# Attention scores: low-key correction as two half-height matmuls fed by a DMA-copied upper query half, with earlier transpose turns

A Trainium2 kernel in raw Bass, reviewed for correctness before it was run.

## The reference

~~~python
import jax, jax.numpy as jnp
from jax import lax
import numpy as np
D_MODEL = 1024
BATCH = 1
SEQ = 1024
DEPTH = 1
DEC_BATCH = 1
DEC_SEQ = 1024
PAST_LEN = 128
MIX_WIDTH = D_MODEL
ATTN_WIDTH = MIX_WIDTH // 2
POOL_WIDTH = MIX_WIDTH - ATTN_WIDTH
HEAD_DIM = 64
N_HEADS = ATTN_WIDTH // HEAD_DIM
N_KV_HEADS = 2
GQA_GROUP = N_HEADS // N_KV_HEADS
KV_WIDTH = N_KV_HEADS * HEAD_DIM
ROT_PAIRS = HEAD_DIM // 4
ROPE_THETA = 10000.0
GRID_W = 64
Q_BLOCK = 128
POOL_WINDOWS = (2, 4, 8, 16)
N_POOL_GROUPS = len(POOL_WINDOWS)
POOL_GROUP_W = POOL_WIDTH // N_POOL_GROUPS
IN_WIDTH = ATTN_WIDTH + 2 * KV_WIDTH + POOL_WIDTH
N_EXPERTS = 16
CAPACITY_FACTOR = 2
D_FF = 2048
LN_EPS = 1e-5
RMS_EPS = 1e-6
ALPHA = (2.0 * DEPTH) ** 0.25
BETA = (8.0 * DEPTH) ** -0.25
kernel_name = "hybrid_attn_pool_ec_moe_encoder"
def layer_norm(x, g, b):
    xf = x.astype(jnp.float32)
    mu = jnp.mean(xf, axis=-1, keepdims=True)
    var = jnp.mean(jnp.square(xf - mu), axis=-1, keepdims=True)
    return ((xf - mu) * lax.rsqrt(var + LN_EPS) * g.astype(jnp.float32) + b.astype(jnp.float32)).astype(x.dtype)
def rms_norm(x, g):
    xf = x.astype(jnp.float32)
    return (xf * lax.rsqrt(jnp.mean(xf * xf, axis=-1, keepdims=True) + RMS_EPS) * g.astype(jnp.float32)).astype(x.dtype)
def rope_half(u, cos, sin):
    u1, u2 = jnp.split(u, 2, axis=-1)
    return jnp.concatenate([u1 * cos - u2 * sin, u2 * cos + u1 * sin], axis=-1)
def axial_tables(seq_len, dtype):
    rows = seq_len // GRID_W
    row = jnp.repeat(jnp.arange(rows), GRID_W).astype(jnp.float32)
    col = jnp.tile(jnp.arange(GRID_W), rows).astype(jnp.float32)
    inv_freq = ROPE_THETA ** (-jnp.arange(ROT_PAIRS, dtype=jnp.float32) / ROT_PAIRS)
    ang_r = row[:, None] * inv_freq[None, :]
    ang_c = col[:, None] * inv_freq[None, :]
    tabs = [jnp.cos(ang_r), jnp.sin(ang_r), jnp.cos(ang_c), jnp.sin(ang_c)]
    return [t[:, None, :].astype(dtype) for t in tabs]
def axial_rope(x, tabs):
    cos_r, sin_r, cos_c, sin_c = tabs
    xr, xc = jnp.split(x, 2, axis=-1)
    return jnp.concatenate([rope_half(xr, cos_r, sin_r), rope_half(xc, cos_c, sin_c)], axis=-1)
def block_attention(q, k, v):
    B, S = q.shape[0], q.shape[1]
    nblk = S // Q_BLOCK
    scale = HEAD_DIM ** -0.5
    qb = q.reshape(B, nblk, Q_BLOCK, N_KV_HEADS, GQA_GROUP, HEAD_DIM).transpose(1, 0, 2, 3, 4, 5)
    def one_block(qblk):
        s = jnp.einsum('bqhgd,bkhd->bhgqk', qblk, k).astype(jnp.float32) * scale
        p = jax.nn.softmax(s, axis=-1)
        return jnp.einsum('bhgqk,bkhd->bqhgd', p.astype(v.dtype), v)
    ob = lax.map(one_block, qb)
    return ob.transpose(1, 0, 2, 3, 4, 5).reshape(B, S, N_HEADS * HEAD_DIM)
def pool_mixer(u, w_pool, pool_scale):
    B, S, _ = u.shape
    ug = u.reshape(B, S, N_POOL_GROUPS, POOL_GROUP_W)
    cs = jnp.cumsum(ug.astype(jnp.float32), axis=1)
    cs = jnp.concatenate([jnp.zeros((B, 1, N_POOL_GROUPS, POOL_GROUP_W), jnp.float32), cs], axis=1)
    t = jnp.arange(S)
    outs = []
    for g, w in enumerate(POOL_WINDOWS):
        lo = jnp.clip(t - w // 2, 0, S)
        hi = jnp.clip(t - w // 2 + w, 0, S)
        csg = cs[:, :, g, :]
        win_sum = jnp.take(csg, hi, axis=1) - jnp.take(csg, lo, axis=1)
        cnt = (hi - lo).astype(jnp.float32)[None, :, None]
        outs.append(win_sum / cnt - ug[:, :, g, :].astype(jnp.float32))
    m = jnp.stack(outs, axis=2).astype(u.dtype)
    y = jnp.einsum('bsgc,gcd->bsgd', m, w_pool).reshape(B, S, POOL_WIDTH)
    return y * pool_scale
def token_mixer(x, w_in, q_norm_g, k_norm_g, w_pool, pool_scale, w_out):
    B, S, _ = x.shape
    proj = x @ w_in
    q = proj[..., :ATTN_WIDTH].reshape(B, S, N_HEADS, HEAD_DIM)
    k = proj[..., ATTN_WIDTH:ATTN_WIDTH + KV_WIDTH].reshape(B, S, N_KV_HEADS, HEAD_DIM)
    v = proj[..., ATTN_WIDTH + KV_WIDTH:ATTN_WIDTH + 2 * KV_WIDTH].reshape(B, S, N_KV_HEADS, HEAD_DIM)
    u = proj[..., ATTN_WIDTH + 2 * KV_WIDTH:]
    tabs = axial_tables(S, x.dtype)
    q = axial_rope(rms_norm(q, q_norm_g), tabs)
    k = axial_rope(rms_norm(k, k_norm_g), tabs)
    attn = block_attention(q, k, v)
    pool = pool_mixer(u, w_pool, pool_scale)
    return jnp.concatenate([attn, pool], axis=-1) @ w_out
def expert_choice_ffn(x, w_router, w_gate, w_up, w_down):
    B, S, D = x.shape
    n_tok = B * S
    cap = (CAPACITY_FACTOR * n_tok) // N_EXPERTS
    tok = x.reshape(n_tok, D)
    aff = jax.nn.softmax((tok @ w_router).astype(jnp.float32), axis=-1)
    gate, idx = lax.top_k(aff.T, cap)
    xe = jnp.take(tok, idx, axis=0)
    h = jax.nn.silu(jnp.einsum('ecd,edf->ecf', xe, w_gate)) * jnp.einsum('ecd,edf->ecf', xe, w_up)
    ye = jnp.einsum('ecf,efd->ecd', h, w_down) * gate[..., None].astype(x.dtype)
    out = jnp.zeros_like(tok).at[idx.reshape(-1)].add(ye.reshape(-1, D))
    return out.reshape(B, S, D)
def trunk(x, ln_in_g, ln_in_b, w_in, q_norm_g, k_norm_g, w_pool, pool_scale, w_out,
          ln1_g, ln1_b, w_router, w_gate, w_up, w_down, ln2_g, ln2_b):
    x = layer_norm(x, ln_in_g, ln_in_b)
    for l in range(DEPTH):
        mix = token_mixer(x, w_in[l], q_norm_g[l], k_norm_g[l], w_pool[l], pool_scale[l], w_out[l])
        x = layer_norm(ALPHA * x + mix, ln1_g[l], ln1_b[l])
        ff = expert_choice_ffn(x, w_router[l], w_gate[l], w_up[l], w_down[l])
        x = layer_norm(ALPHA * x + ff, ln2_g[l], ln2_b[l])
    return x
def setup_inputs(seed: int = 0) -> dict:
    key = jax.random.key(seed)
    ks = jax.random.split(key, 20)
    f32 = jnp.float32
    nrm = lambda k, shape, s: jax.random.normal(k, shape, f32) * s
    return {
        "x_prompt": jax.random.normal(ks[0], (BATCH, SEQ, D_MODEL), f32),
        "x_sample": jax.random.normal(ks[1], (DEC_BATCH, DEC_SEQ, D_MODEL), f32),
        "ln_in_g": 1.0 + nrm(ks[2], (D_MODEL,), 0.02),
        "ln_in_b": nrm(ks[3], (D_MODEL,), 0.02),
        "w_in": nrm(ks[4], (DEPTH, D_MODEL, IN_WIDTH), D_MODEL ** -0.5),
        "q_norm_g": 1.0 + nrm(ks[5], (DEPTH, HEAD_DIM), 0.02),
        "k_norm_g": 1.0 + nrm(ks[6], (DEPTH, HEAD_DIM), 0.02),
        "w_pool": nrm(ks[7], (DEPTH, N_POOL_GROUPS, POOL_GROUP_W, POOL_GROUP_W), POOL_GROUP_W ** -0.5),
        "pool_scale": 1.0 + nrm(ks[8], (DEPTH, POOL_WIDTH), 0.02),
        "w_out": nrm(ks[9], (DEPTH, MIX_WIDTH, D_MODEL), BETA * MIX_WIDTH ** -0.5),
        "ln1_g": 1.0 + nrm(ks[10], (DEPTH, D_MODEL), 0.02),
        "ln1_b": nrm(ks[11], (DEPTH, D_MODEL), 0.02),
        "w_router": nrm(ks[12], (DEPTH, D_MODEL, N_EXPERTS), D_MODEL ** -0.5),
        "w_gate": nrm(ks[13], (DEPTH, N_EXPERTS, D_MODEL, D_FF), D_MODEL ** -0.5),
        "w_up": nrm(ks[14], (DEPTH, N_EXPERTS, D_MODEL, D_FF), D_MODEL ** -0.5),
        "w_down": nrm(ks[15], (DEPTH, N_EXPERTS, D_FF, D_MODEL), BETA * D_FF ** -0.5),
        "ln2_g": 1.0 + nrm(ks[16], (DEPTH, D_MODEL), 0.02),
        "ln2_b": nrm(ks[17], (DEPTH, D_MODEL), 0.02),
    }
def reference(x_prompt, x_sample, ln_in_g, ln_in_b, w_in, q_norm_g, k_norm_g, w_pool, pool_scale,
              w_out, ln1_g, ln1_b, w_router, w_gate, w_up, w_down, ln2_g, ln2_b):
    y_prompt = trunk(x_prompt, ln_in_g, ln_in_b, w_in, q_norm_g, k_norm_g, w_pool, pool_scale, w_out,
                     ln1_g, ln1_b, w_router, w_gate, w_up, w_down, ln2_g, ln2_b)
    y_sample = trunk(x_sample, ln_in_g, ln_in_b, w_in, q_norm_g, k_norm_g, w_pool, pool_scale, w_out,
                     ln1_g, ln1_b, w_router, w_gate, w_up, w_down, ln2_g, ln2_b)
    return (y_prompt, y_sample)
_drawn_inputs = setup_inputs
def setup_inputs(seed=0):
    import zlib
    import numpy as np
    out = dict(_drawn_inputs(seed))
    spreads = {}
    factors = {'ln_in_b': 2.867,
     'q_norm_g': 8.0,
     'k_norm_g': 8.0,
     'pool_scale': 7.677,
     'ln1_g': 2.688,
     'ln1_b': 2.755,
     'ln2_g': 2.855,
     'ln2_b': 2.874}
    for name, (base, spread) in spreads.items():
        noise = np.random.default_rng([zlib.crc32(name.encode()), seed]).standard_normal(out[name].shape)
        drawn = base * np.exp(spread * noise) if base else spread * noise
        out[name] = __import__('jax').numpy.asarray(drawn.astype(out[name].dtype))
    for name, factor in factors.items():
        out[name] = (out[name] * factor).astype(out[name].dtype)
    return out
~~~

## The kernel before

This version passed the check below.

Parts that the change does not touch are left out, as marked.

~~~python
import numpy as np
from contextlib import ExitStack
import concourse.bass as bass
from concourse import mybir
def encoder_layer(nc, x, ln_in_g, ln_in_b, w_in, qk_gain, w_pool, pool_scale, w_out, ln1_g, ln1_b, w_router,
                  w_gate, w_up, w_down, ln2_g, ln2_b, rope_cos, rope_sin, pool_edge, eye, flip, out):
    f32, f32r, u32 = mybir.dt.float32, mybir.dt.float32r, mybir.dt.uint32
    ALU, ACT, AX = mybir.AluOpType, mybir.ActivationFunctionType, mybir.AxisListType
    P = 128
    TOK, D = x.shape
    GROUPS = 2
    SEQ = TOK // GROUPS
    KD = D // P
    HD = 64
    HEADS, KVH = 8, 2
    AW, KVW = HEADS * HD, KVH * HD
    QKW = AW + KVW
    QKVW = AW + 2 * KVW
    WINDOWS = (2, 4, 8, 16)
    PAD = max(WINDOWS) // 2
    NW = len(WINDOWS)
    E, _, F = w_gate.shape
    KF = F // P
    CAP = 2 * SEQ // E
    LN_EPS, RMS_EPS, ALPHA = 1e-5, 1e-6, 2.0 ** 0.25
    TILES = TOK // P
    GT = SEQ // P
    def dram(name, shape, dt=f32):
        return nc.dram_tensor(name, shape, dt, kind="Internal").ap()
    xln_d = dram("xln_d", (TOK, D))
    KVC = AW // KVH + 2 * HD
# ... lines 32 to 38 left out
    with ctx:
        def sem(name):
            return ctx.enter_context(nc.semaphore(name))
        def alloc(stack):
            return lambda name, shape, dt=f32: stack.enter_context(nc.sbuf_tensor(name, shape, dt))
        def palloc(stack):
            return lambda name, shape, dt=f32: stack.enter_context(nc.psum_tensor(name, shape, dt))
        def at(eng, value):
            return value if isinstance(value, int) else eng.snap(value)
        def steps(eng, n, body):
            body(0, True, False)
            with eng.Fori(1, n - 1) as i:
# ... lines 51 to 62 left out
        QC = AW // KVH
        W_RING = 3
        early = sb("early", [P, max(GT * (QC + 2 * HD), W_RING * D)])
        q_raw = early[:, 0:GT * QC].rearrange("p (t c) -> p t c", c=QC)
        k_raw = early[:, GT * QC:GT * (QC + HD)].rearrange("p (t c) -> p t c", c=HD)
        v_raw = early[:, GT * (QC + HD):GT * (QC + 2 * HD)].rearrange("p (t c) -> p t c", c=HD)
        wo_raw = early[:, 0:W_RING * D].rearrange("p (k c) -> p k c", c=D)
        ident_r = sb("ident_r", [P, P], f32r)
        sa = ExitStack()
        sb, pb = alloc(sa), palloc(sa)
        PAIRS = TILES // 2
        win_h = sb("win_h", [P, KD, w_in.shape[1]], f32r)
        win_l = sb("win_l", [P, KD, w_in.shape[1]], f32r)
        RAW = 6
        W_EARLY = 2
        W_COLS = w_in.shape[1]
# ... lines 79 to 96 left out
        ps_kv = pb("ps_kv", [P, 512])
        ps_u = [pb(f"ps_u{i}", [P, 2, 2 * P]) for i in range(2)]
        sa.close()
        keep = ExitStack()
        sb = alloc(keep)
        SLOTS = KVH * GROUPS
        QH = HEADS // KVH
        PAIR_H = QH // 2
        mix_at = sb("mix_at", [P, KVH, PAIR_H, TOK])
        mix_pl = sb("mix_pl", [P, NW, TOK])
        sB = ExitStack()
        sb, pb = alloc(sB), palloc(sB)
        QB = 2 * P
        NQB = QH * SEQ // QB
        kd_h = sb("kd_h", [P, GT, P], f32r)
        kd_l = sb("kd_l", [P, GT, P], f32r)
        kt_h = sb("kt_h", [P, 2 * SEQ], f32r)
        kt_l = sb("kt_l", [P, 2 * SEQ], f32r)
        v_hl = sb("v_hl", [P, GT, P], f32r)
        q_hl = sb("q_hl", [P, 2, GT, P], f32r)
        qt_hl = sb("qt_hl", [P, 2, SEQ], f32r)
        prob = sb("prob", [P, 2, SEQ])
        pt_h = sb("pt_h", [P, 2, GT, QB], f32r)
        pt_l = sb("pt_l", [P, 2, GT, QB], f32r)
        o_hl = sb("o_hl", [P, 2, QB])
        at_tok = sb("at_tok", [P, GT, 2 * HD])
        nmax = sb("nmax", [P, 2])
        rsum = sb("rsum", [P, 2 * GT])
        rinv = sb("rinv", [P, 2 * GT])
        ident2 = sb("ident2", [P, HD])
        upad = sb("upad", [P, SEQ + 2 * PAD])
        win_a = sb("win_a", [P, SEQ + 2 * PAD])
        win_b = sb("win_b", [P, SEQ + 2 * PAD])
        edge_t = sb("edge_t", [P, NW, 2, PAD])
        wp_sb = sb("wp_sb", [P, NW, P])
        psc = sb("psc", [P, NW])
        ps_s = [pb(f"ps_s{i}", [P, SEQ]) for i in range(2)]
        ps_t = [pb(f"ps_t{i}", [P, 4, P]) for i in range(2)]
        ps_pv = pb("ps_pv", [P, 512])
        ps_m = pb("ps_m", [P, 4, P])
        sB.close()
        sc = ExitStack()
        sb, pb = alloc(sc), palloc(sc)
        KM = w_out.shape[0] // P
# ... lines 141 to 166 left out
        RING = 4
        CHUNK = KD * 2 * P
# ... lines 169 to 178 left out
        FB = 2 * P
        sg = sb("sg", [P, GROUPS, FB])
        hf = sb("hf", [P, 2, GROUPS, FB])
        LN_SLOTS = 8
        LN_QUARTER = TILES // 4
# ... lines 184 to 194 left out
        HALF = SEQ // 2
        GOFF = E
        HT = HALF // P
        ROWS = GROUPS * 2 * E
# ... lines 199 to 237 left out
        FBLK = F // FB
        KC = KD // 2
        NUP = 2 * FBLK
        NCHUNK = NUP + KF // 2
        GU = 3 * FBLK
        W_ROUND = 16 * (2 * NUP + KF // 2) // RING
        XR = GROUPS * KD // 4
        LN_STATS = {2: (0, 1, 2), 3: (3, 4, 5), 4: (6, 7)}
        LN_CENTRE = {5: (0, 1, 2), 6: (3, 4), 7: (5, 6, 7)}
        LN_SCALE = {5: (0, 1), 6: (2, 3), 7: (4, 5), 8: (6,), 9: (7,), 11: (8,), 12: (9, 10), 13: (11, 12),
                    14: (13, 14), 15: (15,)}
        def x_bank(n, start):
            if not start:
                return ps_x[:, :, :]
            return ps_y[n // 2][:, (n % 2) * 512:(n % 2 + 1) * 512].rearrange("p (k t) -> p k t", t=P)
        def used(e, c):
            if c < NUP:
                return gu_done, GU * e + 3 * (c // 2) + (3 if c % 2 else 1)
            return dn_done, (KF // 2) * e + (c - NUP) + 1
        def landed(e, c):
            return W_ROUND * e + 16 * (2 * (c // RING) + 2 if c < NUP else 2 * (NUP // RING) + (c - NUP) // RING + 1)
        stage_over = sem("stage_over")
        ident_ready = sem("ident_ready")
        b_const, q_in, k_in, v_in = sem("b_const"), sem("q_in"), sem("k_in"), sem("v_in")
        k_hi, k_split, v_hi, v_split = sem("k_hi"), sem("k_split"), sem("v_hi"), sem("v_split")
        q_split = sem("q_split")
        s_done, max_ready, exp_ready, t_done = sem("s_done"), sem("max_ready"), sem("exp_ready"), sem("t_done")
        pt_hi, pt_lo, pv_done, o_ready = sem("pt_hi"), sem("pt_lo"), sem("pv_done"), sem("o_ready")
        m_full, m_free = sem("m_full"), sem("m_free")
        kt_full, kt_free = sem("kt_full"), sem("kt_free")
        u_in, m_ready, pm_done, pl_ready = sem("u_in"), sem("m_ready"), sem("pm_done"), sem("pl_ready")
        def stage_end(eng, n):
            eng.drain().then_inc(stage_over, 1)
            eng.wait_ge(stage_over, 5 * n)
        NSTEP = QH * GT
        k_turn_at = {7: (0, 0), 9: (0, 1), 23: (1, 0), 25: (1, 1)}
        q_turn_at = {3: 0, 5: 1}
        def before_step(t, last):
            found = []
            if t in k_turn_at and not last:
                found.append(("K", *k_turn_at[t]))
            if t < NSTEP and t % GT in q_turn_at and not (last and t // GT + 1 == QH):
                found.append(("Q", (t // GT + 1) % QH, q_turn_at[t % GT]))
            return found
        def after_step(t, start):
            pv = t // 2 - 1 if t % 2 == 0 else None
            add = (t - 3) // 2 if t % 2 == 1 else None
            back = (t - 4) // 2 if t % 2 == 0 else None
            if back is not None and (back // (NQB // QH)) % 2 == 0:
                back = None
            return tuple(None if b is not None and (b < 0 and start or b >= NQB) else b for b in (pv, add, back))
        def turns_of(last):
            found = []
            for t in range(NSTEP + (3 if last else 0)):
                found += before_step(t, last)
                _, add, back = after_step(t, False)
                found += [("add", add)] if add is not None else []
                found += [("back", back)] if back is not None else []
            return {what: n for n, what in enumerate(found)}
        turn_mid, turn_last = turns_of(False), turns_of(True)
        TURNS = len(turn_mid)
        first_turns = [("Q", 0, 0), ("Q", 0, 1)]
        TURN0 = len(first_turns) - 3
        def turn_no(s, last, what):
            return TURNS * s + TURN0 + (turn_last if last else turn_mid)[what]
        def q_turn(s, first, last, h):
            if h == 0:
                return len(first_turns) - 1 if first else turn_no(s - 1, False, ("Q", 0, 1))
            return turn_no(s, last, ("Q", h, 1))
        gain_in, eye_in, rope_in = sem("gain_in"), sem("eye_in"), sem("rope_in")
        x_in = [sem(f"x_in{i}") for i in range(2)]
# ... lines 309 to 324 left out
        def _(sp):
# ... lines 326 to 345 left out
            def load_k(s, first):
                rows = bass.ds(at(sp, s * SEQ), SEQ)
                if not first:
                    sp.wait_ge(k_split, 2 * s)
                sp.dma_start(k_raw[:, :, :], k_d[rows, :].rearrange("(t p) c -> p t c", p=P)).then_inc(k_in, 16)
            def load_v(s, first):
                rows = bass.ds(at(sp, s * SEQ), SEQ)
                if not first:
                    sp.wait_ge(v_split, s)
                sp.dma_start(v_raw[:, :, :], v_d[rows, :].rearrange("(t p) c -> p t c", p=P)).then_inc(v_in, 16)
            def load_q(s, first):
                rows = bass.ds(at(sp, s * SEQ), SEQ)
                if not first:
                    sp.wait_ge(q_split, QH * s)
                sp.dma_start(q_raw[:, :, :], q_d[rows, :].rearrange("(t p) c -> p t c", p=P)).then_inc(q_in, 16)
            def stage_a(b, first, last_b):
                if last_b:
                    for tt in range(2):
                        sp.wait_ge(k_st[tt], 16 * 2 * b)
                        sp.wait_ge(q_st[tt], 16 * 2 * b)
                        sp.wait_ge(v_st[tt], 16 * 2 * b)
                    load_k(0, True)
                    load_q(0, True)
                    load_v(0, True)
                for hf in range(2):
                    j = 2 * b + hf
                    rows = [bass.ds(at(sp, j * (2 * P) + k * P), P)
                            for k in range(6 if not last_b else 4 - 2 * hf)]
                    for tt in range(2):
                        if not (last_b and hf == 1):
                            sp.wait_ge(xln_ready, 2 * j + 3 + tt)
                            sp.dma_start(xln_d[rows[2 + tt], :], xln[:, tt, :]).then_inc(xln_st[tt], 16)
                        if not last_b:
                            sp.dma_start(xin[:, tt, :], x[rows[4 + tt], :]).then_inc(x_in[tt], 16)
                    for tt in range(2):
                        sp.wait_ge(v_ready, 2 * j + tt + 1)
                        sp.wait_ge(roped, 2 * j + tt + 1)
                        sp.dma_start(q_t[:, rows[tt], :].rearrange("v p c -> p v c"),
                                     qkv[:, tt, :, 0:KVC - 2 * HD]).then_inc(q_st[tt], 16)
                        sp.dma_start(k_t[:, rows[tt], :].rearrange("v p c -> p v c"),
                                     qkv[:, tt, :, KVC - 2 * HD:KVC - HD]).then_inc(k_st[tt], 16)
                        sp.dma_start(v_t[:, rows[tt], :].rearrange("v p c -> p v c"),
                                     qkv[:, tt, :, KVC - HD:KVC]).then_inc(v_st[tt], 16)
            steps(sp, PAIRS // 2, stage_a)
            stage_end(sp, 1)
            for tt in range(2):
                sp.wait_ge(xln_st[tt], 16 * PAIRS)
                sp.wait_ge(q_st[tt], 16 * PAIRS)
                sp.wait_ge(k_st[tt], 16 * PAIRS)
                sp.wait_ge(v_st[tt], 16 * PAIRS)
                sp.wait_ge(u_st[tt], 8 * PAIRS)
            for dst, src in ((ident2[0:HD, :], eye[0:HD, 0:HD]), (ident2[HD:P, :], eye[0:HD, 0:HD]),
                             (edge_t[:, :, :, :], pool_edge.rearrange("p (w s n) -> p w s n", w=NW, s=2)),
                             (wp_sb[:, :, :], w_pool.rearrange("w c d -> c w d")),
                             (psc[:, :], pool_scale)):
                sp.dma_start(dst, src).then_inc(b_const, 16)
            def stage_b(s, first, last_s):
                if not last_s:
                    load_k(s + 1, False)
                    load_v(s + 1, False)
                    load_q(s + 1, False)
            steps(sp, SLOTS, stage_b)
            sp.wait_ge(k_split, 2 * SLOTS)
            sp.wait_ge(v_split, SLOTS)
            sp.wait_ge(q_split, QH * SLOTS)
            for k in range(KM):
                if k >= W_RING:
                    sp.wait_ge(wo_lo, k - W_RING + 1)
                sp.dma_start(wo_raw[:, k % W_RING, :], w_out[k * P:(k + 1) * P, :]).then_inc(wo_in[k % W_RING], 16)
            for dst, src in ((wr_sb[:, :, :], w_router.rearrange("(k p) e -> p k e", p=P)),
                             (gain_b[:, 0, :], ln1_g), (gain_b[:, 1, :], ln1_b)):
                sp.dma_start(dst, src).then_inc(c_const, 16)
            stage_end(sp, 2)
            for k in range(2):
                sp.dma_start(res[:, k, :], xln_d[k * P:(k + 1) * P, :]).then_inc(res_in[k], 16)
            def stage_c(b, first, last_b):
                rows = [bass.ds(at(sp, (2 * b + k) * P), P) for k in range(2 if last_b else 4)]
                for sl in range(2):
                    i = 2 * b + sl
                    if not last_b:
                        sp.wait_ge(r_ready, 2 * i + 2)
                        sp.dma_start(res[:, sl, :], xln_d[rows[2 + sl], :]).then_inc(res_in[sl], 16)
                    sp.wait_ge(h_ready, i + 1)
                    sp.dma_start(h_d[rows[sl], :], hid[:, sl, :]).then_inc(h_st[sl], 16)
                    sp.wait_ge(acc_ready, i + 1)
                    sp.dma_start(acc_d[rows[sl], :], acc[:, sl, :]).then_inc(acc_st[sl], 16)
            steps(sp, TILES // 2, stage_c)
            for sl in range(2):
                sp.wait_ge(h_st[sl], 8 * TILES)
# ... lines 435 to 439 left out
            LN_MOVES = {8: [("in", 0), ("in", 1)], 9: [("in", 2), ("in", 3)], 10: [("in", 4), ("in", 5)],
# ... lines 441 to 455 left out
            def stage_e(e, first, last_e):
                ex = bass.ds(e, 1)
                for c in range(NCHUNK):
                    if not (first and c < RING):
                        sp.wait_ge(w_lo, NCHUNK * e + c - RING + 1)
                    if c < NUP:
                        j, kh = divmod(c, 2)
                        dst = w_raw[:, c % RING, :].rearrange("p (k u f) -> p k u f", k=KC, u=2)
                        for u, w in enumerate((w_gate, w_up)):
                            src = w[ex, kh * KC * P:(kh + 1) * KC * P, j * FB:(j + 1) * FB]
                            sp.dma_start(dst[:, :, u, :], src.rearrange("o (k p) f -> p (o k) f", p=P)
                                         ).then_inc(w_dma[c % RING], 16)
                    else:
                        m = c - NUP
                        src = w_down[ex, m * 2 * P:(m + 1) * 2 * P, :].rearrange("o (k p) d -> p (o k) d", p=P)
# ... lines 471 to 481 left out
        def _(pe):
            def x_transposes(j, start):
                for tt in range(2):
# ... lines 485 to 489 left out
                    for k in range(KD):
                        last = nc.tensor.transpose(ps_xt[tt][:, k, :], xln[:, tt, k * P:(k + 1) * P], ident[:, :])
                    last.then_inc(xt_done, 1)
            def qkv_product(j, hf, tt, start):
# ... lines 494 to 496 left out
                for ps, c0, c1, done in ((ps_q, 0, AW, q_done), (ps_kv, AW, QKVW, kv_done)):
# ... lines 498 to 500 left out
                    for k in range(KD):
                        if start and c0 == 0:
                            pe.wait_ge(win_hi, k + 1)
                            pe.wait_ge(win_lo, k + 1)
                        t = slice(tt * P, (tt + 1) * P)
                        for n, (a, w) in enumerate(((xt_h, win_h), (xt_h, win_l), (xt_l, win_h))):
                            last = nc.tensor.matmul(ps[:, 0:c1 - c0], a[:, hf, k, t], w[:, k, c0:c1],
                                                    start=k == 0 and n == 0, stop=k == KD - 1 and n == 2)
                    last.then_inc(done, 1)
            def u_product(j, hf, cp, start):
# ... lines 511 to 514 left out
                for c in range(2):
                    c0 = QKVW + (2 * cp + c) * P
                    for k in range(KD):
                        for n, (w, a) in enumerate(((win_h, xt_h), (win_h, xt_l), (win_l, xt_h))):
                            last = nc.tensor.matmul(ps_u[cp][:, c, :], w[:, k, c0:c0 + P], a[:, hf, k, :],
                                                    start=k == 0 and n == 0, stop=k == KD - 1 and n == 2)
                last.then_inc(u_done, 1)
# ... lines 522 to 531 left out
            pe.wait_ge(eye_in, 16)
            x_transposes(0, True)
            steps(pe, PAIRS // 2, stage_a)
            stage_end(pe, 1)
            pe.wait_ge(ident_ready, 1)
            def through_m(number, what, s):
                if what[0] == "K":
                    _, lo, r = what
                    src = (kd_h, kd_l)[lo]
                    pe.wait_ge(k_split, 2 * s + 2)
                else:
                    _, h, r = what
                    src = q_hl[:, h % 2, :, :]
                    pe.wait_ge(q_split, QH * s + h + 1)
                if not isinstance(number, int) or number > 0:
                    pe.wait_ge(m_free, number)
                for c in range(4):
                    last = nc.tensor.transpose(ps_m[:, c, :].bitcast(f32r), src[:, 4 * r + c, :], ident_r[:, :])
                last.then_inc(m_full, 1)
            def scores(s, t, kt_at, early, q_number):
                h = t // GT
                keys = [bass.ds(at(pe, kt_at + c * 512), 512) for c in range(SEQ // 512)]
                if t % GT == 0:
                    pe.wait_ge(m_free, q_number + 1)
                if not early:
                    pe.wait_ge(exp_ready, NSTEP * s + t - 1)
                q = qt_hl[:, h % 2, (t % GT) * P:(t % GT + 1) * P]
                for c in range(SEQ // 512):
                    cols = slice(c * 512, (c + 1) * 512)
                    nc.tensor.matmul(ps_s[t % 2][:, cols], q, kt_h[:, keys[c]], start=True, stop=False)
                    last = nc.tensor.matmul(ps_s[t % 2][:, cols], q, kt_l[:, keys[c]], start=False, stop=True)
                last.then_inc(s_done, 1)
            for lo in range(2):
                if lo:
                    pe.wait_ge(k_split, 2)
                else:
                    pe.wait_ge(k_hi, 1)
                for c in range(GT):
                    last = nc.tensor.transpose(ps_s[lo][:, c * P:(c + 1) * P].bitcast(f32r), (kd_h, kd_l)[lo][:, c, :],
                                               ident_r[:, :])
                last.then_inc(kt_full, 1)
            for n, what in enumerate(first_turns):
                through_m(n, what, 0)
            pe.wait_ge(kt_free, 2)
            scores(0, 0, 0, True, q_turn(0, True, False, 0))
            scores(0, 1, 0, True, None)
            pe.wait_ge(b_const, 80)
            def stage_b(s, first, last_s):
                here = at(pe, (s % 2) * SEQ)
                there = at(pe, ((s + 1) % 2) * SEQ)
                def m_turn(what):
                    pe.wait_ge(m_free, turn_no(s, last_s, what))
                def transposes(t):
                    pe.wait_ge(exp_ready, NSTEP * s + t + 1)
                    for r in range(2):
                        if not (first and t == 0):
                            pe.wait_ge(pt_lo, 2 * (NSTEP * s + t) + r - 1)
                        for c in range(4):
                            k = 4 * r + c
                            last = nc.tensor.transpose(ps_t[r][:, c, :], prob[:, t % 2, k * P:(k + 1) * P], ident[:, :])
                        last.then_inc(t_done, 1)
                def values(b):
                    pe.wait_ge(pt_lo, 2 * (NSTEP * s + 2 * b + 2))
                    if b == 0:
                        pe.wait_ge(v_split, s + 1)
                    if not (first and b == 0):
                        pe.wait_ge(o_ready, NQB * s + b)
                    for k in range(GT):
                        for n, pt in enumerate((pt_h, pt_l)):
                            last = nc.tensor.matmul(ps_pv[:, 0:QB], v_hl[:, k, :], pt[:, b % 2, k, :],
                                                    start=k == 0 and n == 0, stop=k == GT - 1 and n == 1)
                    last.then_inc(pv_done, 1)
                def add_halves(b):
                    pe.wait_ge(o_ready, NQB * s + b + 1)
                    m_turn(("add", b))
                    for c in range(2):
                        last = nc.tensor.matmul(ps_m[:, c, 0:HD], o_hl[:, b % 2, c * P:(c + 1) * P], ident2[:, :],
                                                start=True, stop=True)
                    last.then_inc(m_full, 1)
                def back(b):
                    m_turn(("back", b))
                    for c in range(2):
                        i = (2 * b + c) % GT
                        last = nc.tensor.transpose(ps_m[:, c, :], at_tok[:, i, :], ident[:, :])
                    last.then_inc(m_full, 1)
                for t in range(NSTEP + (3 if last_s else 0)):
                    if t < NSTEP:
                        if t + 2 < NSTEP:
                            scores(s, t + 2, here, False, q_turn(s, first, last_s, (t + 2) // GT))
                        elif not last_s:
                            scores(s + 1, t + 2 - NSTEP, there, False, q_turn(s + 1, False, None, 0))
                        for what in before_step(t, last_s):
                            ahead = what[0] == "K" or what[1] == 0
                            through_m(turn_no(s, last_s, what), what, s + 1 if ahead else s)
                        transposes(t)
                    pv, add, bk = after_step(t, first)
                    if pv is not None:
                        values(pv)
                    if add is not None:
                        add_halves(add)
                    if bk is not None:
                        back(bk)
            steps(pe, SLOTS, stage_b)
            for n in range(GROUPS * NW):
                g, w = divmod(n, NW)
                pe.wait_ge(m_ready, n + 1)
                if n >= 2:
                    pe.wait_ge(pl_ready, n - 1)
                for c in range(SEQ // 512):
                    last = nc.tensor.matmul(ps_s[n % 2][:, c * 512:(c + 1) * 512], wp_sb[:, w, :],
                                            mix_pl[:, w, g * SEQ + c * 512:g * SEQ + (c + 1) * 512], start=True, stop=True)
                last.then_inc(pm_done, 1)
            stage_end(pe, 2)
            def out_proj(i, sl, c, start, first_tile):
                if c == 0:
                    pe.wait_ge(mx_lo, i + 1)
                if not start:
                    pe.wait_ge(r_ready, 2 * i - 3 + c)
                for k in range(KM):
                    if first_tile and c == 0:
                        pe.wait_ge(wo_lo, k + 1)
                    cols = slice(c * 512, (c + 1) * 512)
                    for n, (a, w) in enumerate(((mx_h, wo_h), (mx_h, wo_l), (mx_l, wo_h))):
                        last = nc.tensor.matmul(ps_o[sl][:, cols], a[:, sl, k, :], w[:, k, cols],
                                                start=k == 0 and n == 0, stop=k == KM - 1 and n == 2)
                last.then_inc(o_done, 1)
            def h_transposes(i, sl, start):
# ... lines 659 to 661 left out
                for k in range(KD):
                    last = nc.tensor.transpose(ps_ht[:, k, :], hid[:, sl, k * P:(k + 1) * P], ident[:, :])
                last.then_inc(ht_done, 1)
            def router(i, start):
# ... lines 666 to 668 left out
                for k in range(KD):
                    last = nc.tensor.matmul(ps_l[:, 0:E], ht[:, k, :], wr_sb[:, k, :], start=k == 0, stop=k == KD - 1)
                last.then_inc(l_done, 1)
            def stage_c(b, first):
                for sl in range(2):
# ... lines 674 to 678 left out
                    if not (first and sl == 0):
                        h_transposes(i - 1, 1 - sl, first)
            stage_c(0, True)
            pe.wait_ge(c_const, 48)
            for sl in range(2):
# ... lines 684 to 698 left out
            nc.tensor.transpose(ps_x[:, 0, 0:ROWS], top_v[:, :], ident[0:ROWS, 0:ROWS])
            nc.tensor.transpose(ps_x[:, 0, ROWS:2 * ROWS], top_f[:, :], ident[0:ROWS, 0:ROWS]).then_inc(d_step, 1)
            pe.wait_ge(flip_in, 16)
            pe.wait_ge(cols_ready, 1)
            nc.tensor.matmul(ps_x[:, 1, 0:2 * ROWS], flip_sb[:, :], cols_vf[:, :, :].rearrange("p c r -> p (c r)"),
                             start=True, stop=True).then_inc(d_step, 1)
            pe.wait_ge(top_ready, 2)
            def x_round(e, n, start):
# ... lines 707 to 781 left out
        def _(act):
# ... lines 783 to 847 left out
            def v_hi_copy(s, first):
# ... lines 849 to 851 left out
                nc.scalar.activation(v_hl[:, :, 0:HD], v_raw[:, :, :], ACT.Copy).then_inc(v_hi, 1)
            def from_m(number, what, kt_at):
                act.wait_ge(m_full, number + 1)
                src = ps_m[:, :, :].rearrange("p c t -> p (c t)")
                if what[0] == "K":
                    _, lo, r = what
                    nc.scalar.activation((kt_h, kt_l)[lo][:, bass.ds(kt_at + r * 512, 512)], src, ACT.Copy).then_inc(m_free, 1)
                else:
                    _, h, r = what
                    last = nc.scalar.activation(qt_hl[:, h % 2, r * 512:(r + 1) * 512], src, ACT.Copy, scale=HD ** -0.5)
                    last.then_inc(m_free, 1)
            def exp(s, t, early):
                act.wait_ge(max_ready, NSTEP * s + t + 1)
# ... lines 865 to 870 left out
            for lo in range(2):
                act.wait_ge(kt_full, lo + 1)
                nc.scalar.activation((kt_h, kt_l)[lo][:, 0:SEQ], ps_s[lo][:, :], ACT.Copy).then_inc(kt_free, 1)
            for n, what in enumerate(first_turns):
                from_m(n, what, 0)
            v_hi_copy(0, True)
            exp(0, 0, True)
            exp(0, 1, True)
            def stage_b(s, first, last_s):
                def hi(t):
                    b = t // 2
# ... lines 882 to 891 left out
                for t in range(NSTEP + (3 if last_s else 0)):
# ... lines 893 to 906 left out
                    if bk is not None:
                        act.wait_ge(m_full, turn_no(s, last_s, ("back", bk)) + 1)
                        pair, qb = divmod(bk % NQB, GT)
                        off = pair * TOK + (qb % (GT // 2)) * QB
                        nc.scalar.activation(mix[:, bass.ds((col if bk >= 0 else col_before) + off, QB)],
                                             ps_m[:, 0:2, :].rearrange("p c t -> p (c t)"), ACT.Copy).then_inc(m_free, 1)
            steps(act, SLOTS, stage_b)
            def mix_hi(i, sl, start):
# ... lines 915 to 917 left out
                nc.scalar.activation(mx_h[:, sl, 0:NW, :], mix_at.rearrange("p v j t -> p (v j) t")[:, :, cols], ACT.Copy)
                nc.scalar.activation(mx_h[:, sl, NW:KM, :], mix_pl[:, :, cols], ACT.Copy).then_inc(mx_hi, 1)
            def wo_hi_copy(k):
                act.wait_ge(wo_in[k % W_RING], 16 * (k // W_RING + 1))
# ... lines 922 to 935 left out
            def logit_copy(i):
                act.wait_ge(l_done, i + 1)
                nc.scalar.activation(logits[:, bass.ds(i, 1), :], ps_l[:, 0:E].unsqueeze(1), ACT.Copy).then_inc(l_ready, 1)
            def ht_copy(i, start):
                act.wait_ge(ht_done, i + 1)
# ... lines 941 to 959 left out
            def w_hi_copy(e, c, start):
                act.wait_ge(w_dma[c % RING], landed(e, c))
                if not start:
                    act.wait_ge(*(used(e, c - RING) if c >= RING else used(e - 1, NCHUNK + c - RING)))
                nc.scalar.activation(w_h[:, c % RING, :], w_raw[:, c % RING, :], ACT.Copy).then_inc(w_hi, 1)
            act.wait_ge(d_exp, 1)
# ... lines 966 to 974 left out
            def stage_e(e, first, last_e):
# ... lines 976 to 1058 left out
                if not last_e:
                    act.wait_ge(dn_done, (KF // 2) * (e + 1))
                    for g in range(GROUPS):
                        if not first:
                            act.wait_ge(scat[g], 16 * e)
                        nc.scalar.activation(ysb[:, g, :], ps_y[g][:, :], ACT.Identity,
                                             scale=gate_w8[:, bass.ds(e + g * GOFF, 1)]).then_inc(y_ready, 1)
            steps(act, E, stage_e)
            for g in range(GROUPS):
# ... lines 1068 to 1070 left out
        def _(dve):
# ... lines 1072 to 1102 left out
            def rms_norm(j, tt, start):
                i = 2 * j + tt
                H = HEADS + KVH
# ... lines 1106 to 1149 left out
            def row_max(s, t):
                dve.wait_ge(s_done, NSTEP * s + t + 1)
                nc.vector.reduce_max(nmax[:, t % 2:t % 2 + 1], ps_s[t % 2][:, :], axis=AX.X,
                                     negate=True).then_inc(max_ready, 1)
            k_lo_sub()
            row_max(0, 0)
            row_max(0, 1)
            v_lo_sub(0)
            def stage_b(s, first, last_s):
                def lo(t):
                    b = t // 2
                    for r in range(2):
                        dve.wait_ge(pt_hi, 2 * (NSTEP * s + t) + r + 1)
                        cols = slice((t % 2) * P, (t % 2 + 1) * P)
                        nc.vector.tensor_tensor(pt_l[:, b % 2, 4 * r:4 * r + 4, cols], ps_t[r][:, :, :],
                                                pt_h[:, b % 2, 4 * r:4 * r + 4, cols].bitcast(f32), ALU.subtract).then_inc(pt_lo, 1)
                for t in range(NSTEP + (3 if last_s else 0)):
                    if t < NSTEP:
# ... lines 1168 to 1175 left out
                    if add is not None:
# ... lines 1177 to 1179 left out
                        dve.drain()
                        dve.wait_ge(m_full, turn_no(s, last_s, ("add", add)) + 1)
                        nc.vector.tensor_tensor(at_tok[:, i:i + 2, (h % 2) * HD:(h % 2 + 1) * HD], ps_m[:, 0:2, 0:HD],
                                                rinv[:, j:j + 2].unsqueeze(2).to_broadcast([P, 2, HD]),
                                                ALU.mult).then_inc(m_free, 1)
            steps(dve, SLOTS, stage_b)
            def mix_lo(i, sl):
# ... lines 1187 to 1357 left out
        def _(pool):
            pool.wait_ge(rope_in, 48)
            def stage_a(b, first, last_b):
                for hf in range(2):
                    j = 2 * b + hf
                    start = first and hf == 0
                    for tt in range(2):
                        i = 2 * j + tt
                        H = HEADS + KVH
# ... lines 1367 to 1390 left out
            def split_q(n):
                s, h = divmod(n, QH)
                pool.wait_ge(q_in, 16 * s + 16)
                if n >= 2:
                    s2, h2 = divmod(n - 2, QH)
                    pool.wait_ge(m_full, q_turn(s2, s2 == 0, s2 == SLOTS - 1, h2) + 1)
                q = q_raw[:, :, h * HD:(h + 1) * HD]
                nc.gpsimd.tensor_copy(q_hl[:, n % 2, :, 0:HD], q)
                pool.drain()
                nc.gpsimd.tensor_tensor(q_hl[:, n % 2, :, HD:P], q, q_hl[:, n % 2, :, 0:HD].bitcast(f32),
                                        ALU.subtract).then_inc(q_split, 1)
            def split_k(s):
                pool.wait_ge(k_in, 16 * s + 16)
                if s == 1:
                    pool.wait_ge(kt_full, 2)
                else:
                    pool.wait_ge(m_full, turn_no(s - 2, False, ("K", 1, 1)) + 1)
                for d in range(2):
                    nc.gpsimd.tensor_copy(kd_h[:, :, d * HD:(d + 1) * HD], k_raw[:, :, :])
# ... lines 1410 to 1509 left out
_INS = ["x", "ln_in_g", "ln_in_b", "w_in", "qk_gain", "w_pool", "pool_scale", "w_out", "ln1_g", "ln1_b", "w_router",
        "w_gate", "w_up", "w_down", "ln2_g", "ln2_b", "rope_cos", "rope_sin", "pool_edge", "eye", "flip"]
def lay_out(x_prompt, x_sample, ln_in_g, ln_in_b, w_in, q_norm_g, k_norm_g, w_pool, pool_scale, w_out,
# ... lines 1513 to 1519 left out
    col = np.tile(np.arange(grid_w), seq // grid_w).astype(np.float32)[:, None] * inv.astype(np.float32)
# ... lines 1521 to 1528 left out
    gains = np.concatenate([np.tile(q_norm_g[0], 8), np.tile(k_norm_g[0], 2)])
    return {
# ... lines 1531 to 1536 left out
        "rope_cos": np.tile(cos, (2, 1)), "rope_sin": np.tile(sin, (2, 1)),
# ... lines 1538 to 1541 left out
def kernel(**inputs):
# ... lines 1543 to 1547 left out
    args = [nc.dram_tensor(f"in_{n}", arrays[f"in_{n}"].shape, mybir.dt.float32, kind="ExternalInput").ap() for n in _INS]
    shape = arrays["in_x"].shape
    y = nc.dram_tensor("out_y", shape, mybir.dt.float32, kind="ExternalOutput").ap()
# ... lines 1551 to 1555 left out
~~~

## The change

The score product keeps the full 128-row matmul of both query halves against `kt_h`, but reduces the `kt_l` correction to the high query half only, dropping the tiny low-by-low term. The two 512-key correction matmuls then use different halves of the array: rows 0–63 from `qt_hl`, and rows 64–127 from a new buffer `qt_up` that SP fills by DMA. The Q and K transpose turns move two steps earlier so that the copy lands before the scores need it. The slot loops on PE and SP are unrolled in Python.

~~~diff
--- before.py
+++ after.py
@@ -114,8 +114,9 @@
         kt_l = sb("kt_l", [P, 2 * SEQ], f32r)
         v_hl = sb("v_hl", [P, GT, P], f32r)
         q_hl = sb("q_hl", [P, 2, GT, P], f32r)
         qt_hl = sb("qt_hl", [P, 2, SEQ], f32r)
+        qt_up = sb("qt_up", [P, 2, SEQ], f32r)
         prob = sb("prob", [P, 2, SEQ])
         pt_h = sb("pt_h", [P, 2, GT, QB], f32r)
         pt_l = sb("pt_l", [P, 2, GT, QB], f32r)
         o_hl = sb("o_hl", [P, 2, QB])
@@ -259,9 +260,9 @@
         stage_over = sem("stage_over")
         ident_ready = sem("ident_ready")
         b_const, q_in, k_in, v_in = sem("b_const"), sem("q_in"), sem("k_in"), sem("v_in")
         k_hi, k_split, v_hi, v_split = sem("k_hi"), sem("k_split"), sem("v_hi"), sem("v_split")
-        q_split = sem("q_split")
+        q_split, q_up = sem("q_split"), sem("q_up")
         s_done, max_ready, exp_ready, t_done = sem("s_done"), sem("max_ready"), sem("exp_ready"), sem("t_done")
         pt_hi, pt_lo, pv_done, o_ready = sem("pt_hi"), sem("pt_lo"), sem("pv_done"), sem("o_ready")
         m_full, m_free = sem("m_full"), sem("m_free")
         kt_full, kt_free = sem("kt_full"), sem("kt_free")
@@ -269,10 +270,10 @@
         def stage_end(eng, n):
             eng.drain().then_inc(stage_over, 1)
             eng.wait_ge(stage_over, 5 * n)
         NSTEP = QH * GT
-        k_turn_at = {7: (0, 0), 9: (0, 1), 23: (1, 0), 25: (1, 1)}
-        q_turn_at = {3: 0, 5: 1}
+        k_turn_at = {5: (0, 0), 7: (0, 1), 21: (1, 0), 23: (1, 1)}
+        q_turn_at = {1: 0, 3: 1}
         def before_step(t, last):
             found = []
             if t in k_turn_at and not last:
                 found.append(("K", *k_turn_at[t]))
@@ -398,14 +399,29 @@
                              (edge_t[:, :, :, :], pool_edge.rearrange("p (w s n) -> p w s n", w=NW, s=2)),
                              (wp_sb[:, :, :], w_pool.rearrange("w c d -> c w d")),
                              (psc[:, :], pool_scale)):
                 sp.dma_start(dst, src).then_inc(b_const, 16)
-            def stage_b(s, first, last_s):
-                if not last_s:
+            def copy_up(s, h):
+                for r in range(2):
+                    if h:
+                        sp.wait_ge(m_free, turn_no(s, s == SLOTS - 1, ("Q", h, r)) + 1)
+                    elif s:
+                        sp.wait_ge(m_free, turn_no(s - 1, False, ("Q", 0, r)) + 1)
+                    else:
+                        sp.wait_ge(m_free, r + 1)
+                    sp.dma_start(qt_up[HD:P, h % 2, r * 512:(r + 1) * 512].bitcast(f32),
+                                 qt_hl[0:HD, h % 2, r * 512:(r + 1) * 512].bitcast(f32)).then_inc(q_up, 16)
+            copy_up(0, 0)
+            for s in range(SLOTS):
+                copy_up(s, 1)
+                if s + 1 < SLOTS:
                     load_k(s + 1, False)
                     load_v(s + 1, False)
                     load_q(s + 1, False)
-            steps(sp, SLOTS, stage_b)
+                copy_up(s, 2)
+                copy_up(s, 3)
+                if s + 1 < SLOTS:
+                    copy_up(s + 1, 0)
             sp.wait_ge(k_split, 2 * SLOTS)
             sp.wait_ge(v_split, SLOTS)
             sp.wait_ge(q_split, QH * SLOTS)
             for k in range(KM):
@@ -549,18 +565,23 @@
                     last = nc.tensor.transpose(ps_m[:, c, :].bitcast(f32r), src[:, 4 * r + c, :], ident_r[:, :])
                 last.then_inc(m_full, 1)
             def scores(s, t, kt_at, early, q_number):
                 h = t // GT
-                keys = [bass.ds(at(pe, kt_at + c * 512), 512) for c in range(SEQ // 512)]
+                keys = [slice(kt_at + c * 512, kt_at + (c + 1) * 512) for c in range(SEQ // 512)]
+                tok = slice((t % GT) * P, (t % GT + 1) * P)
                 if t % GT == 0:
                     pe.wait_ge(m_free, q_number + 1)
                 if not early:
                     pe.wait_ge(exp_ready, NSTEP * s + t - 1)
-                q = qt_hl[:, h % 2, (t % GT) * P:(t % GT + 1) * P]
                 for c in range(SEQ // 512):
-                    cols = slice(c * 512, (c + 1) * 512)
-                    nc.tensor.matmul(ps_s[t % 2][:, cols], q, kt_h[:, keys[c]], start=True, stop=False)
-                    last = nc.tensor.matmul(ps_s[t % 2][:, cols], q, kt_l[:, keys[c]], start=False, stop=True)
+                    nc.tensor.matmul(ps_s[t % 2][:, c * 512:(c + 1) * 512], qt_hl[:, h % 2, tok], kt_h[:, keys[c]],
+                                     start=True, stop=False)
+                if t % GT == 0:
+                    pe.wait_ge(q_up, 32 * (QH * s + h + 1))
+                for c, q in enumerate((qt_hl, qt_up)):
+                    rows = slice(c * HD, (c + 1) * HD)
+                    last = nc.tensor.matmul(ps_s[t % 2][:, c * 512:(c + 1) * 512], q[rows, h % 2, tok], kt_l[rows, keys[c]],
+                                            start=False, stop=True)
                 last.then_inc(s_done, 1)
             for lo in range(2):
                 if lo:
                     pe.wait_ge(k_split, 2)
@@ -576,10 +597,9 @@
             scores(0, 0, 0, True, q_turn(0, True, False, 0))
             scores(0, 1, 0, True, None)
             pe.wait_ge(b_const, 80)
             def stage_b(s, first, last_s):
-                here = at(pe, (s % 2) * SEQ)
-                there = at(pe, ((s + 1) % 2) * SEQ)
+                here, there = (s % 2) * SEQ, ((s + 1) % 2) * SEQ
                 def m_turn(what):
                     pe.wait_ge(m_free, turn_no(s, last_s, what))
                 def transposes(t):
                     pe.wait_ge(exp_ready, NSTEP * s + t + 1)
@@ -630,9 +650,10 @@
                     if add is not None:
                         add_halves(add)
                     if bk is not None:
                         back(bk)
-            steps(pe, SLOTS, stage_b)
+            for s in range(SLOTS):
+                stage_b(s, s == 0, s == SLOTS - 1)
             for n in range(GROUPS * NW):
                 g, w = divmod(n, NW)
                 pe.wait_ge(m_ready, n + 1)
                 if n >= 2:
~~~

## The check

The check is the build for the chip, then a run in the instruction-level simulator with its race detector on. The run must end, and the outputs must be finite and agree with the reference within bounds. The ways it can end:

A. it passes
B. a data race: two accesses to the same memory (SBUF, PSUM or DRAM) that nothing orders, a PSUM bank conflict among them
C. a semaphore race: a wait that different increments can meet, or an increment or clear that is not ordered with a wait and can change what the wait sees
D. deadlock or hang: instructions wait on each other for ever, whether the build finds the cycle, the simulator stops, or the run times out
E. NaN or inf turns up in an output or on the way
F. wrong values: finite, but they differ from the reference by more than the check allows
G. a read of memory that was never written or still holds another tile's data, or an access out of bounds
H. the build refuses the kernel: no space, an operand or instruction that the hardware rules do not allow, or a check of the builder such as low-precision accumulation
I. the chip stops the program with an error

## The review, before the run

**Riskiest place: turn numbers on `ps_m`, `m_full` and `m_free`.** Every turn through `ps_m` after the two first turns has a number from `turn_no`, which is `TURNS * s + TURN0 + index`. `TURN0 = len(first_turns) - 3 = -1`.

The 3 stands for the three turns that `after_step` drops in the first slot: back −2 (t=0), add −1 (t=1) and back −1 (t=2). The constant is right only if all three precede every real turn.

Old order: back −2, add −1, back −1, then Q(1,0) at t=3 with index 3. Its number is 2, directly after first turns 0 and 1.

New `q_turn_at = {1: 0, 3: 1}`: back −2 (index 0), Q(1,0) (1), add −1 (2), back −1 (3), Q(1,1) (4). In slot 0, Q(1,0) gets number −1+1 = 0, but it is really turn 2. Q(1,1) gets 3, which is correct, and later turns and slots agree again. One number is wrong.

Consequences in slot 0:
- PE: `through_m` with number 0 skips its `m_free` wait. This is harmless, because `scores(0, 0, …)` already waited for `m_free` ≥ 2.
- ACT: `from_m` waits for `m_full` ≥ 1, already met by the first turns. Its order behind the PE transposes would then have to come from other waits, whose lines are not shown.
- SP: `copy_up(0, 1)` with r=0 waits for `m_free` ≥ 0+1. SP has just waited for 2 in `copy_up(0, 0)`, so this never blocks. The DMA reads `qt_hl[0:HD, 1, 0:512]` at once, while ACT writes those bytes only at step t=1. The write should give `m_free` = 3, so the wait should be for 3. Nothing orders the read after the write. This holds whatever the hidden ACT order is.

**Secondary effect on `q_up`.** Three DMAs (Q0 r0, Q0 r1, Q1 r0) can now be in flight on `q_up` while PE waits for 32. The third increment is not ordered with that wait. The Trainium skill's DMA page warns that increments from a later DMA in flight can satisfy such a wait before the earlier one has landed. A strict semaphore checker could report this before ACT reaches its conflicting write.

**Stale contents.** The early read finds whatever stage A left at that address. By the sizes shown, `qt_hl` starts about 100 KiB above the stage base, where stage A probably held weight staging. The values would then be finite but wrong.

**Checked and found safe:**
- Reuse of `qt_hl` by ACT two heads later: PE passed `q_up` ≥ 32·(n+1) before that head's scores, and its later `m_full` orders ACT after the DMA read.
- Reuse of `qt_up`: the DMA for head h waits on `m_free` of Q(h, r), which follows the transposes PE issued after all scores of head h−2.
- `q_up` totals in normal operation: two DMAs of 16 per head, waited as `32 * (QH * s + h + 1)`.
- K turns at 5, 7, 21, 23: `load_k` follows `copy_up(s, 1)`, whose last turn is t=3, so no cycle appears. Waits that are too low cannot add a hang.
- PSUM: the two `kt_l` matmuls write separate 2 KiB banks and continue groups opened with `start=True`.
- Row halves: `kd_h` is visibly duplicated in both column halves. `kt_l` rows 64–127 must likewise repeat k_lo, and the old full-height product relied on that.
- Space: 8 KiB more per partition, roughly 190 KiB in all by the visible sizes.
- Numerics: dropping low×low matches the projection code, which uses three of four products.

**Build.** The DMA bitcasts both sides to f32, so it does not cast, as the Trainium skill's DMA page requires on the SP queue. A back-end rule on who may produce an f32r matmul operand is a residual risk, since every other f32r tensor shown is engine-written.

Least trust: `TURN0` with the new `q_turn_at`, through the wait in `copy_up(0, 1)`.

A 2%, B 53%, C 18%, D 2%, E 1%, F 5%, G 8%, H 10%, I 1%.

Forecast: B

## The result

The version read memory that it had not written, or went out of bounds.

~~~text
RuntimeError: Attempt to read data for sbuf tensor qt_hl (id: 42) accessed memory that's potentially conflicting with
  - xin (line 43, 
~~~

## The repair

A later version passed the same check. Against the failing version:

~~~diff
--- before.py
+++ after.py
@@ -255,30 +255,31 @@
             if c < NUP:
                 return gu_done, GU * e + 3 * (c // 2) + (3 if c % 2 else 1)
             return dn_done, (KF // 2) * e + (c - NUP) + 1
         def landed(e, c):
             return W_ROUND * e + 16 * (2 * (c // RING) + 2 if c < NUP else 2 * (NUP // RING) + (c - NUP) // RING + 1)
         stage_over = sem("stage_over")
         ident_ready = sem("ident_ready")
         b_const, q_in, k_in, v_in = sem("b_const"), sem("q_in"), sem("k_in"), sem("v_in")
         k_hi, k_split, v_hi, v_split = sem("k_hi"), sem("k_split"), sem("v_hi"), sem("v_split")
-        q_split, q_up = sem("q_split"), sem("q_up")
+        q_split = sem("q_split")
+        q_up = [sem(f"q_up{r}") for r in range(2)]
         s_done, max_ready, exp_ready, t_done = sem("s_done"), sem("max_ready"), sem("exp_ready"), sem("t_done")
         pt_hi, pt_lo, pv_done, o_ready = sem("pt_hi"), sem("pt_lo"), sem("pv_done"), sem("o_ready")
         m_full, m_free = sem("m_full"), sem("m_free")
         kt_full, kt_free = sem("kt_full"), sem("kt_free")
         u_in, m_ready, pm_done, pl_ready = sem("u_in"), sem("m_ready"), sem("pm_done"), sem("pl_ready")
         def stage_end(eng, n):
             eng.drain().then_inc(stage_over, 1)
             eng.wait_ge(stage_over, 5 * n)
         NSTEP = QH * GT
-        k_turn_at = {5: (0, 0), 7: (0, 1), 21: (1, 0), 23: (1, 1)}
-        q_turn_at = {1: 0, 3: 1}
+        k_turn_at = {7: (0, 0), 9: (0, 1), 23: (1, 0), 25: (1, 1)}
+        q_turn_at = {3: 0, 5: 1}
         def before_step(t, last):
             found = []
             if t in k_turn_at and not last:
                 found.append(("K", *k_turn_at[t]))
             if t < NSTEP and t % GT in q_turn_at and not (last and t // GT + 1 == QH):
                 found.append(("Q", (t // GT + 1) % QH, q_turn_at[t % GT]))
             return found
         def after_step(t, start):
             pv = t // 2 - 1 if t % 2 == 0 else None
@@ -403,19 +404,19 @@
             def copy_up(s, h):
                 for r in range(2):
                     if h:
                         sp.wait_ge(m_free, turn_no(s, s == SLOTS - 1, ("Q", h, r)) + 1)
                     elif s:
                         sp.wait_ge(m_free, turn_no(s - 1, False, ("Q", 0, r)) + 1)
                     else:
                         sp.wait_ge(m_free, r + 1)
                     sp.dma_start(qt_up[HD:P, h % 2, r * 512:(r + 1) * 512].bitcast(f32),
-                                 qt_hl[0:HD, h % 2, r * 512:(r + 1) * 512].bitcast(f32)).then_inc(q_up, 16)
+                                 qt_hl[0:HD, h % 2, r * 512:(r + 1) * 512].bitcast(f32)).then_inc(q_up[r], 16)
             copy_up(0, 0)
             for s in range(SLOTS):
                 copy_up(s, 1)
                 if s + 1 < SLOTS:
                     load_k(s + 1, False)
                     load_v(s + 1, False)
                     load_q(s + 1, False)
                 copy_up(s, 2)
                 copy_up(s, 3)
@@ -569,20 +570,20 @@
                 keys = [slice(kt_at + c * 512, kt_at + (c + 1) * 512) for c in range(SEQ // 512)]
                 tok = slice((t % GT) * P, (t % GT + 1) * P)
                 if t % GT == 0:
                     pe.wait_ge(m_free, q_number + 1)
                 if not early:
                     pe.wait_ge(exp_ready, NSTEP * s + t - 1)
                 for c in range(SEQ // 512):
                     nc.tensor.matmul(ps_s[t % 2][:, c * 512:(c + 1) * 512], qt_hl[:, h % 2, tok], kt_h[:, keys[c]],
                                      start=True, stop=False)
-                if t % GT == 0:
-                    pe.wait_ge(q_up, 32 * (QH * s + h + 1))
+                if t % (GT // 2) == 0:
+                    pe.wait_ge(q_up[(t % GT) // (GT // 2)], 16 * (QH * s + h + 1))
                 for c, q in enumerate((qt_hl, qt_up)):
                     rows = slice(c * HD, (c + 1) * HD)
                     last = nc.tensor.matmul(ps_s[t % 2][:, c * 512:(c + 1) * 512], q[rows, h % 2, tok], kt_l[rows, keys[c]],
                                             start=False, stop=True)
                 last.then_inc(s_done, 1)
             for lo in range(2):
                 if lo:
                     pe.wait_ge(k_split, 2)
                 else:
~~~

## Which parts matter

Each of these was run through the same check:

- only the part of the repair at lines 274 to 275 (from `k_turn_at = {5: (0, 0), 7: (0, 1), 21: (1, 0), 23: (1, 1)}`) of the failing version: passed the check

## Why

**Cause.** The line `q_turn_at = {1: 0, 3: 1}` breaks an assumption in `TURN0 = len(first_turns) - 3`. Turn numbers come from `TURNS * s + TURN0 + index`, with `TURN0` equal to -1. The constant subtracts three turns that `turns_of(False)` lists but that `after_step` drops in the first slot. These are back -2 at t=0, add -1 at t=1 and back -1 at t=2. In that slot the subtraction is right only for a turn listed after all three.

**The numbers.** With the old table, Q(1,0) stood at t=3, index 3, and had number 2. That is its true place, directly after the two first turns 0 and 1.

With the new table the list begins back -2 (0), Q(1,0) (1), add -1 (2), back -1 (3), Q(1,1) (4). In slot 0, Q(1,0) therefore gets number 0, although it is still the third real turn. Q(1,1) gets 3, which is correct. In slot 1, index 0 has number `TURNS - 1`, and the count agrees again. One number in the whole program is wrong.

**How the message arises.**
- SP runs `copy_up(0, 0)`, whose two waits bring it past `m_free` 2.
- `copy_up(0, 1)` with r=0 then waits for `m_free` to reach 0 + 1, which is already met. The right value is 3.
- The DMA is issued at once and reads `qt_hl[0:HD, 1, 0:512]`.
- ACT writes that region only at t=1 of slot 0. Before that it still has `v_hi_copy(0, True)`, both early `exp` calls and step t=0. PE makes the transposes that feed the write only after `scores(0, 3, ...)`.

The bytes had never been written as `qt_hl`. By the message, which is cut off after its first entry, they still belonged to `xin` of the earlier stage, and the simulator refused the read.

The matmul reads of `qt_hl` are not the culprits. Scores of head 1 wait on `q_turn`, which uses Q(1,1), number 3, hence `m_free` of 4.

**The repair.** The two table lines restore `k_turn_at = {7: ...}` and `q_turn_at = {3: 0, 5: 1}`. Run alone, that part passed, so it decides. Q(1,0) again has number 2, and SP waits for `m_free` of 3, which ACT gives after writing the first half. This cures the order and does not merely silence the check. It leaves `TURN0` fragile for the next schedule.

By the arithmetic only the `q_turn_at` line makes the wrong number, because every K turn lies after the three dropped ones. The two lines were run together, so that split is not run.

The rest of the repair turns `q_up` into one semaphore per half, with a wait for a multiple of 16 at each half. It has nothing to do with this failure: it does not change when SP may read. With the tables restored, the single `q_up` also passed. Its wait for head h precedes the Q(h+1, 0) transposes in PE order, so no later copy can enter that count. Using the split with the failing tables is not run.

**Not settled.** ACT's `from_m` also had a low wait for Q(1,0), `m_full` of 1. Whether it could read `ps_m` too early depends on lines left out. The run stopped before any report of a data race or a semaphore race.

## On a chip

By the code, yes: the DMA would copy leftover `xin` bytes into `qt_up` for head 1 of slot 0, tokens 0 to 511, and the `kt_l` correction for those tokens over the second 512 keys, the half that reads `qt_up`, would be wrong, with no error raised by anything shown. The Trainium skill's DMA page says that DMA engines do not wait on semaphores and that any wait happens on the issuing sequencer before dispatch; here SP's wait on `m_free` was too low to order ACT's write before the copy. How far the outputs would move is not run.

## The review in hindsight

The review found the cause exactly: number 0 in place of 2 for Q(1,0), the useless wait in `copy_up(0, 1)`, and the DMA read ahead of ACT's write. It chose B, and the result was G, to which it gave 8%.

"The early read finds whatever stage A left at that address" was right, though the message names `xin` and not weight staging. The step that went wrong is "The values would then be finite but wrong." It assumed the simulator would let such a read through and report the unordered pair when ACT wrote.

The code and the wording of outcome G answered this. `qt_hl` is allocated in a later stage, over space that the stage before has freed. The second head's half had no write at all before this copy, and the copy comes before ACT's first write by a whole step. Here the DMA's read of SBUF bytes that still belong to another tensor is refused when it happens, and the second access of the race comes later.

The remark on `q_up` was sound as a side effect of the early copy, but it was not what stopped the run.

## What to carry to other kernels

When events are moved in a schedule whose semaphore values are computed, recount the numbers for the first trip, and find every constant that corrects for events skipped there. On that trip such a constant holds only for events listed after all the skipped ones. When a new reader is added on another engine, check that its first wait cannot be met before the write it stands for. If the reader is a DMA from an SBUF buffer, as here, the buffer's first write would come after that read and its space held another tensor before, expect the simulator to refuse the read before it reports a race.
